# A change to a kernel

A Trainium2 kernel in Tile. Each change is traced through the code before it is run; then its result is given, and at the end why.

## The inputs

From the reference program:

~~~python
D_MODEL = 1024
BATCH = 1
SEQ = 512
DEPTH = 1
NSA_HEADS = 8
NSA_KV_HEADS = 2
NSA_GROUP = NSA_HEADS // NSA_KV_HEADS
NSA_HEAD_DIM = 128
CMP_BLOCK = 32
CMP_STRIDE = 16
CMP_HIDDEN = 256
SEL_BLOCK = 64
SEL_TOPK = 16
WINDOW = 512
NSA_Q_BLOCK = 64
MLA_HEADS = 8
MLA_Q_RANK = 384
MLA_KV_RANK = 256
MLA_NOPE_DIM = 128
MLA_ROPE_DIM = 64
MLA_QK_DIM = MLA_NOPE_DIM + MLA_ROPE_DIM
MLA_V_DIM = 128
MLA_Q_BLOCK = 128
D_FF = 2816
CONV_WIDTH = 3
ROPE_THETA = 10000.0
NORM_EPS = 1e-6
NEG_INF = -1e30
SEL_FORCE = 1e9
W_NSA_Q = NSA_HEADS * NSA_HEAD_DIM
W_NSA_KV = NSA_KV_HEADS * NSA_HEAD_DIM
IN_SPLITS = (W_NSA_Q,
             W_NSA_KV, W_NSA_KV,
             W_NSA_KV, W_NSA_KV,
             W_NSA_KV, W_NSA_KV,
             3 * NSA_HEADS,
             MLA_Q_RANK, MLA_KV_RANK,
             MLA_ROPE_DIM,
             2 * D_MODEL)
IN_WIDTH = sum(IN_SPLITS)
IN_OFFSETS = tuple(int(v) for v in np.cumsum(IN_SPLITS)[:-1])
~~~

The reference program's inputs, by name, type and shape:

~~~text
x: float32 [1, 512, 1024]
c: float32 [1, 1024]
w_ada: float32 [1, 1024, 6144]
b_ada: float32 [1, 6144]
attn_norm: float32 [1, 1024]
ffn_norm: float32 [1, 1024]
w_in: float32 [1, 1024, 5336]
nsa_q_norm: float32 [1, 128]
nsa_kc_norm: float32 [1, 128]
nsa_ks_norm: float32 [1, 128]
nsa_kw_norm: float32 [1, 128]
cmp_k_pe: float32 [1, 32, 128]
cmp_k_w1: float32 [1, 4096, 256]
cmp_k_w2: float32 [1, 256, 128]
cmp_v_pe: float32 [1, 32, 128]
cmp_v_w1: float32 [1, 4096, 256]
cmp_v_w2: float32 [1, 256, 128]
mla_cq_norm: float32 [1, 384]
mla_ckv_norm: float32 [1, 256]
w_uq: float32 [1, 384, 1536]
w_ukv: float32 [1, 256, 2048]
mla_q_norm: float32 [1, 192]
mla_k_norm: float32 [1, 192]
w_o: float32 [1, 1024, 1024]
w_up: float32 [1, 1024, 5632]
w_conv: float32 [1, 3, 5632]
b_conv: float32 [1, 5632]
w_down: float32 [1, 2816, 1024]
~~~

## The kernel

This version passes the check below. Parts that the changes do not touch are left out, as marked.

~~~python
from contextlib import ExitStack
import numpy as np
import concourse.bass as bass
import concourse.tile as tile
from concourse import mybir
from concourse._compat import with_exitstack
from concourse.masks import make_identity
F32 = mybir.dt.float32
F32R = mybir.dt.float32r
BF16 = mybir.dt.bfloat16
AF = mybir.ActivationFunctionType
ALU = mybir.AluOpType
AX = mybir.AxisListType
P = 128
S = 512
D = 1024
NT = S // P
KD = D // P
HD = 128
EPS = 1e-6
NEG = -1e30
DFF = 2816
NF = DFF // P
O_Q, O_KC, O_VC, O_KS, O_VS, O_KW, O_VW = 0, 1024, 1280, 1536, 1792, 2048, 2304
O_NG, O_CQ, O_CKV, O_KR, O_BG = 2560, 2584, 2968, 3224, 3288
QK = 192
TABW = 1793
RD = 64
XS = ((0, 0, 1, 1), (1, 1, 1, 1))
@with_exitstack
def tile_hybrid_layer(
    ctx: ExitStack,
    tc: tile.TileContext,
    x, w_ada, b_ada, w_in, cmp_k_w1, cmp_v_w1, w_uq, w_ukv, w_o, w_up, w_down,
    vec_a, vec_b, vec_c, row_cq, row_ckv, row_g, cmp_w2, tab, rope_c, rope_s,
    out,
    dbg=None,
):
    nc = tc.nc
    vec, act, pool, pe = nc.vector, nc.scalar, nc.gpsimd, nc.tensor
    dma = nc.sync.dma_start
    dma2 = nc.gpsimd.dma_start
    const = ctx.enter_context(tc.tile_pool(name="const", bufs=1))
    big = ctx.enter_context(tc.tile_pool(name="big", bufs=1))
    wp = ctx.enter_context(tc.tile_pool(name="wp", bufs=1))
    pj = ctx.enter_context(tc.tile_pool(name="pj", bufs=1))
    sm = ctx.enter_context(tc.tile_pool(name="sm", bufs=4))
    ps = ctx.enter_context(tc.tile_pool(name="ps", bufs=2, space=bass.MemoryType.PSUM))
    def dump(name, ap):
        if dbg is not None and name in dbg:
            dma2(dbg[name], ap)
    BANKS = {"S": 2, "T": 2, "O": 1, "G": 2, "F": 1}
    def bank(tag):
        return ps.tile([P, 512], F32, name="ps" + tag, tag=tag, bufs=BANKS[tag])
    BIG = {"hT": 16, "U": 8, "KV": 8, "cq": 10, "q": 4, "ml": 12}
    def slot(tag, name, dtype=F32):
        return big.tile([P, 512], dtype, name=name, tag=tag, bufs=BIG[tag])
    def f(ap):
        return ap.bitcast(F32)
    def split(hi, lo, src):
        act.activation(hi, src, AF.Copy)
        vec.tensor_sub(lo, src, f(hi))
    def mm(o, lhsT, rhs, start, stop):
        pe.matmul(o, lhsT, rhs, start=start, stop=stop, skip_group_check=True)
    def mm3(o, ah, al, bh, bl, start, stop):
        mm(o, ah, bh, start, False)
        mm(o, ah, bl, False, False)
        mm(o, al, bh, False, stop)
    def raw_unit():
        return wp.tile([P, 512], F32, name="wr", tag="wr", bufs=5)
    def load_w(segs, k0, kk, raw=None):
        n = sum(g[2] for g in segs)
        assert kk * n <= 512
        raw = raw_unit() if raw is None else raw
        wh = wp.tile([P, 512], F32R, name="wh", tag="wh", bufs=4)
        wl = wp.tile([P, 512], F32R, name="wl", tag="wl", bufs=4)
        rv, hv, lv = (a[:, :kk * n].rearrange("p (k n) -> p k n", k=kk) for a in (raw, wh, wl))
        at = 0
        for src, c0, m in segs:
            dma(rv[:, :, at:at + m],
                src[k0 * P:(k0 + kk) * P, c0:c0 + m].rearrange("(k p) n -> p k n", p=P))
            at += m
        split(wh[:, :kk * n], wl[:, :kk * n], raw[:, :kk * n])
        return hv, lv
    def gemv_step(acc, w, k, init):
        if k == 0 and init:
            vec.tensor_scalar(acc, w, csil[:, 0:1], None, op0=ALU.mult)
        else:
            vec.scalar_tensor_tensor(acc, w, csil[:, k:k + 1], acc, op0=ALU.mult, op1=ALU.add)
    def gemv(acc, c0, init, ks=range(KD)):
        for k in ks:
            w = raw_unit()
            dma(w, w_ada[k * P:(k + 1) * P, c0:c0 + 512])
            gemv_step(acc, w, k, init)
    def rstd(o, ss, n, shape):
        ms = sm.tile(list(shape), F32, name="ms", tag="ms")
        vec.tensor_scalar(ms, ss, 1.0 / n, EPS, op0=ALU.mult, op1=ALU.add)
        nh = neghalf[:shape[0]]
        nh = nh.to_broadcast(list(shape)) if len(shape) == 2 else nh.unsqueeze(2).to_broadcast(list(shape))
        pool.tensor_tensor(o, ms, nh, op=ALU.pow)
    ident = const.tile([P, P], F32, name="ident")
    make_identity(nc, ident)
    identb = const.tile([P, P], BF16, name="identb")
    vec.tensor_copy(identb, ident)
    neghalf = const.tile([P, 1], F32, name="neghalf")
    vec.memset(neghalf, -0.5)
    ones = const.tile([P, P], F32, name="ones")
    vec.memset(ones, 1.0)
    fold = const.tile([P, 64], F32, name="fold")
    vec.tensor_add(fold, ident[:, 0:64], ident[:, 64:128])
    colA = const.tile([P, 64], F32, name="colA")
    colB = const.tile([P, 76], F32, name="colB")
    gcol = const.tile([P, 1], F32, name="gcol")
    qcol = const.tile([P, 1], F32, name="qcol")
    csil = const.tile([P, KD], F32, name="csil")
    cw = const.tile([P, 4, 2 * NF], F32, name="cw")
    pe_t = colB[:, 12:76]
    mA = const.tile([P, KD], F32, name="mA")
    mS = const.tile([P, KD], F32, name="mS")
    fA = const.tile([P, KD], F32, name="fA")
    fS = const.tile([P, KD], F32, name="fS")
    maskb = const.tile([P, P], BF16, name="maskb")
    tabs = const.tile([P, TABW], F32, name="tabs")
    CT, ST = tabs[:, 0:512], tabs[:, 512:1024]
    mC = tabs[:, 1024:1280].rearrange("p (t d) -> p t d", t=NT)
    mSn = tabs[:, 1280:1536].rearrange("p (t d) -> p t d", t=NT)
    maskc = tabs[:, 1536:1664].rearrange("p (t n) -> p t n", t=NT)
    md, rowc = tabs[:, 1664:1792], tabs[:, 1792:1793]
    rowg = const.tile([P, 384], F32, name="rowg")
    g_mk, g_mq = rowg[:, 0:RD], rowg[:, RD:2 * RD]
    g_k = rowg[:, P:3 * P].rearrange("p (a d) -> p a d", a=2)
    gates = const.tile([P, 24, NT], F32, name="gates")
    krr = const.tile([P, NT, RD], F32, name="krr")
    krp = const.tile([P, NT, 2, RD], F32, name="krp")
    pool.memset(krp, 0.0)
    sskr = const.tile([P, NT], F32, name="sskr")
    kch = const.tile([P, 64], F32R, name="kch")
    kcl = const.tile([P, 64], F32R, name="kcl")
    vch = const.tile([32, 2, HD], F32R, name="vch")
    vcl = const.tile([32, 2, HD], F32R, name="vcl")
    hTh, hTl = [], []
    cqT, ckvT = [], []
    def gemm256(segs, post, lhs=None, side=None, per=0):
        lh, ll = lhs or (hTh, hTl)
        bs = [bank("G"), bank("G")]
        for u in range(4):
            wh, wl = load_w(segs, 2 * u, 2)
            for kk in range(2):
                k = 2 * u + kk
                for t in range(NT):
                    ts = slice(t * P, (t + 1) * P)
                    mm3(bs[t // 2][:, (t % 2) * 256:(t % 2 + 1) * 256], lh[k][:, ts], ll[k][:, ts],
                        wh[:, kk, :], wl[:, kk, :], t % 2 == 0 and k == 0, k == KD - 1)
            for _ in range(per):
                next(side, None)
        for th in range(2):
            post(th, bs[th])
    def rope_2x2(b, th, gain, m, name, C_t, S_t):
        qg = pj.tile([P, 512], F32, name=name, tag="qg")
        vec.tensor_mul(qg.rearrange("p (t e) -> p t e", t=m), b.rearrange("p (t e) -> p t e", t=m), gain)
        a1 = pj.tile([P, 512], F32, name="a1", tag="t1")
        a2 = pj.tile([P, 512], F32, name="a2", tag="t2")
        Cv = C_t[:, 2 * th:2 * th + 2, :].unsqueeze(2).to_broadcast([P, 2, 2, HD])
        vec.tensor_tensor(a1.rearrange("p (t h d) -> p t h d", t=2, h=2),
                          qg.rearrange("p (t h d) -> p t h d", t=2, h=2), Cv, op=ALU.mult)
        sv = S_t[:, 2 * th:2 * th + 2, :]
        vec.tensor_tensor(
            a2.rearrange("p (t h x d) -> p t h x d", t=2, h=2, x=2),
            bass.AP(tensor=qg.tensor, offset=qg.offset + 64,
                    ap=[qg.ap[0], [256, 2], [128, 2], [-64, 2], [1, 64]]),
            bass.AP(tensor=sv.tensor, offset=sv.offset, ap=[sv.ap[0], [HD, 2], [0, 2], [64, 2], [1, 64]]),
            op=ALU.mult)
        vec.tensor_add(a1, a1, a2)
        return a1
    def sumsq(b, dst):
        n = b.shape[-1]
        sq = pj.tile([P, QK], F32, name="sq", tag="sqs")
        act.activation(sq[:, 0:n], b, AF.Square, accum_out=dst)
    KV = {}
    def kv_group(g, s1=None, s2=None):
# ... lines 181 to 184 left out
        def post_k(th, b):
            if not tabl:
                for src in (rope_c, rope_s):
                    tt_ = raw_unit().rearrange("p (t d) -> p t d", t=NT)
                    dma(tt_, src)
                    tabl.append(tt_)
            s4 = sm.tile([P, 4], F32, name="s4")
            for i in range(4):
                sumsq(b[:, i * HD:(i + 1) * HD], s4[:, i:i + 1])
            r4 = sm.tile([P, 4], F32, name="r4")
            rstd(r4, s4, HD, [P, 4])
            gk = g_k.rearrange("p a d -> p (a d)")[:, None, :].to_broadcast([P, 2, 256])
            a = rope_2x2(b, th, gk, 2, "kg", tabl[0], tabl[1])
            kn = pj.tile([P, 512], F32, name="kn", tag="qg")
            vec.tensor_mul(kn.rearrange("p (a d) -> p a d", a=4), a.rearrange("p (a d) -> p a d", a=4),
                           r4.unsqueeze(2).to_broadcast([P, 4, HD]))
            tr = bank("F")
            for br in range(2):
# ... lines 203 to 205 left out
            for br in range(2):
                cs = slice(th * 256, (th + 1) * 256)
                split(Kt[br][0][:, cs], Kt[br][1][:, cs], tr[:, br * 256:(br + 1) * 256])
        gemm256([(w_in, O_KS + g * P, P), (w_in, O_KW + g * P, P)], post_k, None, s1, 4 if s1 else 0)
        V = []
        def post_v(th, b):
            vh, vl = slot("KV", f"Vh{th}", F32R), slot("KV", f"Vl{th}", F32R)
            split(vh, vl, b)
            V.append((vh, vl))
        gemm256([(w_in, O_VS + g * P, P), (w_in, O_VW + g * P, P)], post_v, None, s2, 4 if s2 else 0)
        KV[g] = (Kt, V)
    NQ = {}
    def q_head(h):
        b = bank("G")
        for u in range(2):
            wh, wl = load_w([(w_in, O_Q + h * P, P)], 4 * u, 4)
            for kk in range(4):
                k = 4 * u + kk
                mm3(b, wh[:, kk, :], wl[:, kk, :], hTh[k], hTl[k], k == 0, k == KD - 1)
        qg = pj.tile([P, 512], F32, name="qgT", tag="qg")
        act.activation(qg, b, AF.Copy, scale=qcol)
        sq = pj.tile([P, 512], F32, name="sqT", tag="t1")
        act.activation(sq, b, AF.Square)
        sb = bank("F")
        for t in range(NT):
            mm(sb[:, t:t + 1], sq[:, t * P:(t + 1) * P], ones[:, 0:1], True, True)
        rq = sm.tile([P, NT], F32, name="rq", tag="rq")
        rstd(rq, sb[:, 0:NT], HD, [P, NT])
        a2 = pj.tile([P, 512], F32, name="a2", tag="t2")
        vec.tensor_mul(a2[0:64, :], qg[64:128, :], ST[64:128, :])
        vec.tensor_mul(a2[64:128, :], qg[0:64, :], ST[0:64, :])
        a1 = pj.tile([P, 512], F32, name="a1", tag="t1")
        vec.tensor_mul(a1, qg, CT)
        vec.tensor_add(a1, a1, a2)
        qh, ql = slot("q", "qh", F32R), slot("q", "ql", F32R)
        split(qh, ql, a1)
        NQ[h] = (qh, ql, rq)
    MQ = {}
    def mla_q_pair(p):
# ... lines 245 to 247 left out
        ss = sm.tile([P, 2, NT], F32, name="ssm", tag="ssm")
        rq = sm.tile([P, 2, NT], F32, name="rm", tag="rm")
        sl = [load_w([(w_uq, p * 384, 384)], k, 1) for k in range(3)]
        for th in range(2):
            qn = pj.tile([P, 2, 2, HD], F32, name="qn", tag="qn")
            qr = pj.tile([P, 2, 2, RD], F32, name="qr", tag="qr")
            for tt in range(2):
# ... lines 255 to 257 left out
                for k in range(3):
                    wh, wl = sl[k]
                    mm3(b[:, 0:384], cqT[k][0][:, ts], cqT[k][1][:, ts], wh[:, 0, :], wl[:, 0, :],
                        k == 0, k == 2)
                bv = b[:, 0:384].rearrange("p (h e) -> p h e", h=2)
                for h in range(2):
                    sumsq(bv[:, h, :], ss[:, h, t:t + 1])
                act.activation(qn[:, tt], bv[:, :, 0:HD], AF.Copy)
                vec.tensor_mul(qr[:, tt], bv[:, :, HD:QK], g_mq[:, None, :].to_broadcast([P, 2, RD]))
            a1 = pj.tile([P, 512], F32, name="a1", tag="t1")
            a2 = pj.tile([P, 512], F32, name="a2", tag="t2")
            cv = mC[:, 2 * th:2 * th + 2, :].unsqueeze(2).to_broadcast([P, 2, 2, RD])
            vec.tensor_tensor(a1[:, 0:256].rearrange("p (t h d) -> p t h d", t=2, h=2), qr, cv, op=ALU.mult)
            sv = mSn[:, 2 * th:2 * th + 2, :]
            vec.tensor_tensor(
                a2[:, 0:256].rearrange("p (t h x d) -> p t h x d", t=2, h=2, x=2),
                bass.AP(tensor=qr.tensor, offset=qr.offset + 32,
                        ap=[qr.ap[0], [128, 2], [64, 2], [-32, 2], [1, 32]]),
                bass.AP(tensor=sv.tensor, offset=sv.offset, ap=[sv.ap[0], [RD, 2], [0, 2], [32, 2], [1, 32]]),
                op=ALU.mult)
            vec.tensor_add(a1[:, 0:256], a1[:, 0:256], a2[:, 0:256])
            cs = slice(th * 256, (th + 1) * 256)
            tr = bank("F")
            for h in range(2):
                for tt in range(2):
                    pe.transpose(tr[:, (h * 2 + tt) * P:(h * 2 + tt + 1) * P], qn[:, tt, h, :], ident)
            for h in range(2):
                tv = tr[:, h * 256:(h + 1) * 256]
                act.activation(qnh[h][:, cs], tv, AF.Copy, scale=gcol)
                vec.scalar_tensor_tensor(qnl[h][:, cs], tv, gcol, f(qnh[h][:, cs]), op0=ALU.mult, op1=ALU.subtract)
            tr = bank("F")
            for tt in range(2):
                pe.transpose(tr[:, tt * P:(tt + 1) * P], a1[:, tt * P:(tt + 1) * P], ident)
            split(qrh[:, cs], qrl[:, cs], tr[:, 0:256])
        rstd(rq.rearrange("p h t -> p (h t)"), ss.rearrange("p h t -> p (h t)"), QK, [P, 8])
        MQ[p] = (qnh, qnl, qrh, qrl, rq)
    MK = {}
    def mla_kv(h):
        knh, knl = slot("ml", "knh", F32R), slot("ml", "knl", F32R)
        krh, krl = slot("ml", "krh", F32R), slot("ml", "krl", F32R)
        vh, vl = slot("ml", "vh", F32R), slot("ml", "vl", F32R)
        wh, wl = load_w([(w_ukv, h * 256, 256)], 0, 2)
        kraw = pj.tile([P, NT, HD], F32, name="kraw", tag="qn")
        ss = sm.tile([P, NT], F32, name="ssk", tag="ssk")
        for th in range(2):
            b = bank("G")
            for tt in range(2):
                t = 2 * th + tt
                ts = slice(t * P, (t + 1) * P)
                for k in range(2):
                    mm3(b[:, tt * 256:(tt + 1) * 256], ckvT[k][0][:, ts], ckvT[k][1][:, ts], wh[:, k, :], wl[:, k, :],
                        tt == 0 and k == 0, k == 1)
            bv = b.rearrange("p (t e) -> p t e", t=2)
            t2 = slice(2 * th, 2 * th + 2)
# ... lines 312 to 314 left out
            v2 = slice(th * 256, (th + 1) * 256)
            split(vh[:, v2].rearrange("p (t d) -> p t d", t=2), vl[:, v2].rearrange("p (t d) -> p t d", t=2),
                  bv[:, :, HD:256])
        tot = sm.tile([P, NT], F32, name="tot", tag="tot")
        vec.tensor_add(tot, ss, sskr)
        rk = sm.tile([P, NT], F32, name="rk", tag="rk")
        rstd(rk, tot, QK, [P, NT])
        vec.tensor_mul(kraw, kraw, rk.unsqueeze(2).to_broadcast([P, NT, HD]))
        vec.tensor_mul(krp[:, :, h % 2, :], krr, rk.unsqueeze(2).to_broadcast([P, NT, RD]))
        tr = bank("F")
        for t in range(NT):
            pe.transpose(tr[:, t * P:(t + 1) * P], kraw[:, t, :], ident)
        split(knh, knl, tr)
        tr = bank("F")
        for t in range(NT):
            pe.transpose(tr[:, t * P:(t + 1) * P], krp[:, t].rearrange("p a d -> p (a d)"), ident)
        r0 = RD * (h % 2)
        split(krh[r0:r0 + RD, :], krl[r0:r0 + RD, :], tr[r0:r0 + RD, :])
        MK[h] = (knh, knl, krh, krl, vh, vl)
    with tc.tile_pool(name="p1", bufs=1) as p1:
        def p2k(name, dtype=F32):
            return p1.tile([P, 512], dtype, name=name, tag="p2k", bufs=8)
        xt = [[p2k(f"x{t}_{i}") for i in range(2)] for t in range(NT)]
        qs = [slot("q", f"qs{i}") for i in range(4)]
        rowsA = p1.tile([64, P], F32, name="rowsA")
        dma(rowsA, vec_a)
        for t in range(NT):
            for i in range(2):
                dma(xt[t][i], x[t * P:(t + 1) * P, i * 512:(i + 1) * 512])
        tr = bank("T")
        pe.transpose(tr[:, 0:64], rowsA, ident[0:64, 0:64])
        vec.tensor_copy(colA, tr[:, 0:64])
        cth = sm.tile([P, KD], F32, name="cth")
        act.activation(cth, colA[:, 0:8], AF.Tanh, scale=0.5)
        vec.scalar_tensor_tensor(csil, cth, 1.0, colA[:, 0:8], op0=ALU.add, op1=ALU.mult)
        vec.tensor_scalar(csil, csil, 0.5, None, op0=ALU.mult)
        ssh = sm.tile([P, NT, 2], F32, name="ssh")
        ssx = sm.tile([P, NT], F32, name="ssx")
        rsx = sm.tile([P, NT], F32, name="rsx")
        for t in range(NT):
            for i in range(2):
                scr = pj.tile([P, 512], F32, name="scr", tag="qg")
                act.activation(scr, xt[t][i], AF.Square, accum_out=ssh[:, t, i:i + 1])
            if t % 2:
                t2 = slice(t - 1, t + 1)
# ... lines 360 to 362 left out
        def x_half(i):
            for t in range(NT):
                if XS[i][t]:
                    act.activation(xt[t][i], xt[t][i], AF.Copy, scale=rsx[:, t:t + 1])
                else:
                    vec.tensor_scalar(xt[t][i], xt[t][i], rsx[:, t:t + 1], None, op0=ALU.mult)
            for k in range(4 * i, 4 * i + 4):
                tr = bank("T")
                for t in range(NT):
                    pe.transpose(tr[:, t * P:(t + 1) * P], xt[t][i][:, (k % 4) * P:(k % 4 + 1) * P], ident)
                xk = slot("KV", f"xnT{k}")
                act.activation(xk, tr, AF.Copy)
                xnT.append(xk)
        x_half(0)
        ACC = {}
        def mod_acc(j):
            if j % 2 == 0:
                acc = slot("U", "acc")
                for k in range(KD):
                    a = slot("ml", "ada")
                    dma(a.rearrange("p (s n) -> p s n", s=2),
                        w_ada[k * P:(k + 1) * P, 0:2 * D].rearrange("p (s n) -> p s n", s=2)[:, :, j * P:(j + 2) * P])
                    gemv_step(acc, a, k, True)
                for i in range(2):
                    ACC[j + i] = [acc[:, s * 256 + i * P:s * 256 + (i + 1) * P] for s in range(2)]
        def mod_cols(j):
            b = bank("T")
            for s in range(2):
                mm(b[:, s:s + 1], ACC[j][s], ones[:, 0:1], True, True)
            vec.tensor_add(mS[:, j:j + 1], b[:, 0:1], colA[:, 16 + j:17 + j])
            bp = sm.tile([P, 1], F32, name="bp")
            vec.scalar_tensor_tensor(bp, b[:, 1:2], 1.0, colA[:, 24 + j:25 + j], op0=ALU.add, op1=ALU.add)
            vec.tensor_mul(mA[:, j:j + 1], bp, colA[:, 8 + j:9 + j])
        rowsB = p1.tile([76, P], F32, name="rowsB")
        rows2, rows3 = qs[3][0:88, 256:384], qs[3][0:88, 384:512]
        gcq = qs[0][:, 0:384]
        gckv = qs[1][:, 0:256]
        w2kv = qs[2].rearrange("p (a d) -> p a d", a=4)
        late = [(rowsB, vec_b), (gcq, row_cq.to_broadcast([P, 384])), (tabs, tab),
                (gckv, row_ckv.to_broadcast([P, 256])), (rowg, row_g.to_broadcast([P, 384])),
                (w2kv, cmp_w2), (rows2, vec_c[0:88, :]), (rows3, vec_c[88:176, :])]
        def late_load(i):
            for dst, src in late[i:i + 1]:
                tc.keep_in_program_order(dma(dst, src))
        bA = [bank("G"), bank("G"), bank("S"), bank("S")]
        bF = [bank("O"), bank("F"), None]
        wk = {}
        def prep(k):
            mod_acc(k)
            mod_cols(k)
            wk[k] = (load_w([(w_in, O_NG, 408)], k, 1, slot("cq", "wr1")),
                     load_w([(w_in, O_KC, 384)], k, 1, slot("cq", "wr2")))
            late_load(k)
            h = pj.tile([P, 512], F32, name="h", tag="t1")
            act.activation(h, xnT[k], AF.Identity, scale=mA[:, k:k + 1], bias=mS[:, k:k + 1])
            hh, hl = slot("hT", f"hTh{k}", F32R), slot("hT", f"hTl{k}", F32R)
            split(hh, hl, h)
            hTh.append(hh)
            hTl.append(hl)
        prep(0)
        x_half(1)
        for k in range(KD):
            if k + 1 < KD:
                prep(k + 1)
            if k == 0:
                bF[2] = bank("T")
            hh, hl = hTh[k], hTl[k]
            (w1h, w1l), (w2h, w2l) = wk[k]
            st, sp = k == 0, k == KD - 1
            for t in range(NT):
                ts = slice(t * P, (t + 1) * P)
# ... lines 434 to 439 left out
        vec.tensor_copy(colB, tr[:, 0:76])
        vec.tensor_scalar(qcol, colB[:, 11:12], HD ** -0.5, None, op0=ALU.mult)
        vec.tensor_scalar(gcol, colB[:, 9:10], colB[:, 10:11], QK ** -0.5, op0=ALU.mult, op1=ALU.mult)
        gt = p1.tile([P, NT, 24], F32, name="gt")
        cqn, ckvn = [], []
        for t in range(NT):
            b = bA[t]
            act.activation(gt[:, t, :], b[:, 0:24], AF.Tanh, scale=0.5)
            s1 = sm.tile([P, 1], F32, name="s1")
            sq = pj.tile([P, 512], F32, name="sq", tag="t2")
            act.activation(sq[:, 0:384], b[:, 24:408], AF.Square, accum_out=s1)
            r1 = sm.tile([P, 1], F32, name="r1")
            rstd(r1, s1, 384, [P, 1])
            cn = slot("ml", f"cqn{t}")
            vec.scalar_tensor_tensor(cn[:, 0:384], b[:, 24:408], r1, gcq, op0=ALU.mult, op1=ALU.mult)
            cqn.append(cn)
        vec.tensor_scalar(gates.rearrange("p g t -> p t g"), gt, 0.5, 0.5, op0=ALU.mult, op1=ALU.add)
        for h in range(8):
            vec.tensor_mul(gates[:, 3 * h, 0:1], gates[:, 3 * h, 0:1], rowc)
        bB = [bank("G"), bank("G"), bank("S"), bank("S")]
        bV1 = bank("F")
        for k in range(KD):
            wh, wl = load_w([(w_in, O_CKV, 320), (w_in, O_VC + P, P)], k, 1)
            st, sp = k == 0, k == KD - 1
            for t in range(NT):
                ts = slice(t * P, (t + 1) * P)
                mm3(bB[t][:, 0:320], hTh[k][:, ts], hTl[k][:, ts], wh[:, 0, 0:320], wl[:, 0, 0:320], st, sp)
            mm3(bV1, wh[:, 0, 320:448], wl[:, 0, 320:448], hTh[k], hTl[k], st, sp)
        kc, vc = [], []
        for g in range(2):
            b = bF[g]
            a1 = pj.tile([P, 512], F32, name="a1", tag="t1")
            a2 = pj.tile([P, 512], F32, name="a2", tag="t2")
            vec.tensor_mul(a1, b, CT)
            vec.tensor_mul(a2[0:64, :], b[64:128, :], ST[64:128, :])
            vec.tensor_mul(a2[64:128, :], b[0:64, :], ST[0:64, :])
            o = slot("U", f"kc{g}")
            vec.tensor_add(o, a1, a2)
            kc.append(o)
        for g, b in enumerate((bF[2], bV1)):
            o = slot("U", f"vc{g}")
            act.activation(o, b, AF.Copy)
            vc.append(o)
        gkr = g_mk
        for t in range(NT):
            b = bB[t]
            s1 = sm.tile([P, 1], F32, name="s1")
            sq = pj.tile([P, 512], F32, name="sq", tag="t2")
            act.activation(sq[:, 0:256], b[:, 0:256], AF.Square, accum_out=s1)
            act.activation(sq[:, 256:320], b[:, 256:320], AF.Square, accum_out=sskr[:, t:t + 1])
            r1 = sm.tile([P, 1], F32, name="r1")
# ... lines 491 to 502 left out
        vec.tensor_add(krr, k1, k2)
        for src, nk, dst, nm in ((cqn, 3, cqT, "cqT"), (ckvn, 2, ckvT, "ckvT")):
            for k in range(nk):
                tr = bank("F")
                for t in range(NT):
                    pe.transpose(tr[:, t * P:(t + 1) * P], src[t][:, k * P:(k + 1) * P], ident)
                hh, hl = slot("cq", f"{nm}h{k}", F32R), slot("cq", f"{nm}l{k}", F32R)
                split(hh, hl, tr)
                dst.append((hh, hl))
        vec.tensor_scalar(g_mq, g_mq, QK ** -0.5, None, op0=ALU.mult)
        vec.tensor_copy(maskb, md)
        for i, rows in enumerate((rows2, rows3)):
            tr = bank("T")
            pe.transpose(tr[:, 0:88], rows, ident[0:88, 0:88])
            vec.tensor_copy(cw[:, 2 * i:2 * i + 2, :], tr[:, 0:88].rearrange("p (a b) -> p a b", a=2))
        def compress(src, off, w1, w2, done):
            H = bank("O")
            for b in range(2):
                n = 32 - b
                Xs = [p2k("X", F32R).rearrange("p (l m) -> p l m", l=4) for _ in range(4)]
                for g in range(2):
                    tmp = pj.tile([P, 512], F32, name="xtmp", tag="qn")
                    tv = tmp.rearrange("p (l n) -> p l n", l=16)
                    if b:
                        pool.memset(tv[:, :, 31:32], 0.0)
                    sv = src[g].rearrange("p (n l) -> p l n", l=16)[:, :, b:32]
                    pb = pe_t[:, off + 16 * b:off + 16 * b + 16].unsqueeze(2).to_broadcast([P, 16, n])
                    vec.tensor_add(tv[:, :, 0:n], sv, pb)
                    for h in range(4):
                        X = Xs[h]
                        split(X[:, :, g * 32:(g + 1) * 32], X[:, :, 64 + g * 32:64 + (g + 1) * 32],
                              tv[:, h * 4:(h + 1) * 4, :])
                for u in range(8):
                    wh, wl = load_w([(w1, 0, 256)], 16 * b + 2 * u, 2)
                    for l in range(2):
                        ll = 2 * u + l
                        X = Xs[ll // 4][:, ll % 4, :]
                        mm(H[:, 0:256], X, wh[:, l, :], b == 0 and ll == 0, False)
                        mm(H[:, 0:256], X, wl[:, l, :], False, b == 1 and ll == 15)
                    yield
            hs = pj.tile([P, 512], F32, name="hs", tag="qn")
            act.activation(hs[:, 0:256], H[:, 0:256], AF.Copy)
            ht = bank("T")
            for i in range(2):
                mm(ht[:, i * 64:(i + 1) * 64], hs[:, i * P:(i + 1) * P], fold, True, True)
            th = pj.tile([P, 512], F32, name="th", tag="kr")
            act.activation(th[:, 0:128], ht[:, 0:128], AF.Tanh, scale=0.5)
            vec.scalar_tensor_tensor(th[:, 128:256], th[:, 0:128], 1.0, ht[:, 0:128], op0=ALU.add, op1=ALU.mult)
            vec.tensor_scalar(th[:, 256:384], th[:, 128:256], 0.5, None, op0=ALU.mult)
            o = bank("T")
            for g in range(2):
                for i in range(2):
                    mm(o[0:32, g * P:(g + 1) * P], th[:, 256 + i * 64 + g * 32:256 + i * 64 + g * 32 + 32],
                       w2[:, i, :], i == 0, i == 1)
            done(o[0:32, 0:256].rearrange("p (g d) -> p g d", g=2))
        def done_k(o):
            sq = pj.tile([P, 512], F32, name="sqc", tag="qn")
            sqv = sq[0:32, 0:256].rearrange("p (g d) -> p g d", g=2)
            act.activation(sqv, o, AF.Square)
            s2 = sm.tile([32, 2], F32, name="s2c")
            vec.reduce_sum(s2, sqv, axis=AX.X)
            r2 = sm.tile([32, 2], F32, name="r2c")
            rstd(r2, s2, HD, [32, 2])
            kn = pj.tile([P, 512], F32, name="kcn", tag="kr")
            knv = kn[0:32, 0:256].rearrange("p (g d) -> p g d", g=2)
            vec.tensor_mul(knv, o, r2.unsqueeze(2).to_broadcast([32, 2, HD]))
            tr = bank("T")
            for g in range(2):
                pe.transpose(tr[:, g * 32:(g + 1) * 32], knv[:, g, :], ident[0:32, 0:32])
            kt = pj.tile([P, 512], F32, name="kct", tag="kr")
            vec.tensor_scalar(kt[:, 0:64], tr[:, 0:64], colB[:, 8:9], None, op0=ALU.mult)
            split(kch, kcl, kt[:, 0:64])
        def done_v(o):
            split(vch, vcl, o)
        ck = compress(kc, 0, cmp_k_w1, w2kv[:, 0:2, :], done_k)
        cv = compress(vc, 32, cmp_v_w1, w2kv[:, 2:4, :], done_v)
        kv_group(0, ck, cv)
        for _ in ck:
            pass
        for _ in cv:
# ... lines 583 to 589 left out
    def gate_acc(acc, c0, i):
        vec.memset(acc, 0.0)
        dma2(acc[0:1, :], b_ada[0:1, c0 + i * 512:c0 + (i + 1) * 512])
        gemv(acc, c0 + i * 512, False)
    def gate_out(row, acc, i):
        b = bank("F")
        mm(b, ones, acc, True, True)
        act.activation(row[:, i * 512:(i + 1) * 512], b, AF.Copy, scale=0.5)
    BG, UT = {}, {}
    q_head(0)
    with tc.tile_pool(name="p2", bufs=1) as p2:
        def bgate(i):
            b = bank("G")
            for u in range(2):
                wh, wl = load_w([(w_in, O_BG + i * P, P)], 4 * u, 4)
                for kk in range(4):
                    k = 4 * u + kk
                    mm3(b, wh[:, kk, :], wl[:, kk, :], hTh[k], hTl[k], k == 0, k == KD - 1)
            g = p2.tile([P, 512], F32, name="bg", tag="bg", bufs=2)
            act.activation(g, b, AF.Tanh, scale=0.5)
            BG[i] = g
        def pv(O, first, hf, PT, V):
            PTh, PTl = PT
            a = 2 * hf
            c0 = hf * 256
            for j in range(a + 2):
                vh, vl = V(j)
                if j <= a:
                    o, r = O[:, c0:c0 + 256], slice(j * 256, (j + 1) * 256)
                else:
                    o, r = O[:, c0 + P:c0 + 256], slice((a + 1) * 256, (a + 1) * 256 + P)
                mm3(o, vh, vl, PTh[:, r], PTl[:, r], first and j == 0, j == a + 1)
        def half(hf, qk, Kn, V, rq, gate, O, first):
            a = 2 * hf
            nt = ((a + 1) * P, (a + 2) * P)
            off = (0, nt[0])
            Pt = p2.tile([P, 896], F32, name="Pt", tag="Pt", bufs=2)
            nm = sm.tile([P, 2], F32, name="nm", tag="nm")
            Sb = []
            for x2 in range(2):
# ... lines 630 to 632 left out
                for e, (qh, ql, kh, kl) in enumerate(qk):
                    ts = slice(i * P, (i + 1) * P)
                    mm3(b[:, 0:n], qh[:, ts], ql[:, ts], kh[:, 0:n], kl[:, 0:n], e == 0, False)
                mm(b[:, n - P:n], identb, maskb, False, True)
                vec.tensor_reduce(nm[:, x2:x2 + 1], b[:, 0:n], axis=AX.X, op=ALU.max, negate=True)
                Sb.append(b)
            nb = sm.tile([P, 2], F32, name="nb", tag="nb")
            vec.tensor_mul(nb, nm, rq[:, a:a + 2])
            sums = sm.tile([P, 2], F32, name="sums", tag="sums")
            for x2 in range(2):
                i = a + x2
                act.activation(Pt[:, off[x2]:off[x2] + nt[x2]], Sb[x2][:, 0:nt[x2]], AF.Exp,
                               bias=nb[:, x2:x2 + 1], scale=rq[:, i:i + 1], accum_out=sums[:, x2:x2 + 1])
            r = sm.tile([P, 2], F32, name="r", tag="r")
            vec.reciprocal(r, sums)
            for x2 in range(2):
                v = Pt[:, off[x2]:off[x2] + nt[x2]]
                if gate is None:
                    vec.tensor_scalar(v, v, r[:, x2:x2 + 1], None, op0=ALU.mult)
                else:
                    vec.tensor_scalar(v, v, r[:, x2:x2 + 1], gate[:, a + x2:a + x2 + 1], op0=ALU.mult, op1=ALU.mult)
            blocks = []
            for j in range(a + 2):
                for x2 in range(2):
                    if j <= a + x2:
                        blocks.append(off[x2] + j * P)
            PTh = p2.tile([P, 896], F32R, name="PTh", tag="PTh", bufs=2)
            PTl = p2.tile([P, 896], F32R, name="PTl", tag="PTl", bufs=2)
            for b0 in range(0, len(blocks), 4):
# ... lines 662 to 665 left out
                cs = slice(b0 * P, (b0 + len(bl)) * P)
                split(PTh[:, cs], PTl[:, cs], tr[:, 0:len(bl) * P])
            pv(O, first, hf, (PTh, PTl), V)
        def cmp_lane(h, qh, ql, rq, O):
# ... lines 670 to 676 left out
            sc = sm.tile([P, NT, 32], F32, name="sc", tag="sc", bufs=1)
            vec.tensor_add(sc, bv, maskc)
            nm = sm.tile([P, NT], F32, name="nmc", tag="nmc")
            vec.tensor_reduce(nm, sc, axis=AX.X, op=ALU.max, negate=True)
            nb = sm.tile([P, NT], F32, name="nbc", tag="nbc")
            vec.tensor_mul(nb, nm, rq)
            sums = sm.tile([P, NT], F32, name="sumc", tag="sumc")
            pc = sm.tile([P, NT, 32], F32, name="pc", tag="pc", bufs=1)
# ... lines 685 to 687 left out
            r = sm.tile([P, NT], F32, name="rc", tag="rc")
            vec.reciprocal(r, sums)
            vec.tensor_mul(r, r, gates[:, 3 * h, :])
            vec.tensor_mul(pc, pc, r.unsqueeze(2).to_broadcast([P, NT, 32]))
            tr = bank("T")
            for i in range(NT):
                pe.transpose(tr[0:32, i * P:(i + 1) * P], pc[:, i, :], ident)
            pth = p2.tile([P, 896], F32R, name="pth", tag="PTh", bufs=2)[0:32, 0:512]
            ptl = p2.tile([P, 896], F32R, name="ptl", tag="PTl", bufs=2)[0:32, 0:512]
            split(pth, ptl, tr[0:32, :])
            mm3(O, vch[:, g, :], vcl[:, g, :], pth, ptl, True, False)
        def nsa_head(h):
            qh, ql, rq = NQ[h]
            Kt, V = KV[h // 4]
            O = bank("O")
            cmp_lane(h, qh, ql, rq, O)
            for hf in range(2):
                for br in range(2):
                    kh, kl = Kt[br]
                    def vf(j, br=br):
                        s = slice((j % 2) * 256 + br * P, (j % 2) * 256 + (br + 1) * P)
                        return V[j // 2][0][:, s], V[j // 2][1][:, s]
                    half(hf, [(qh, ql, kh, kl)], None, vf, rq, gates[:, 3 * h + 1 + br, :], O, False)
            return O
        def mla_head(h):
            qnh, qnl, qrh, qrl, rq = MQ[h // 2]
            knh, knl, krh, krl, vh, vl = MK[h]
            rs = slice(RD * (h % 2), RD * (h % 2) + RD)
            O = bank("O")
            for hf in range(2):
                half(hf, [(qnh[h % 2], qnl[h % 2], knh, knl), (qrh[rs], qrl[rs], krh[rs], krl[rs])], None,
                     lambda j: (vh[:, j * P:(j + 1) * P], vl[:, j * P:(j + 1) * P]), rq[:, h % 2, :], None, O,
                     hf == 0)
            return O
        def gemv_cols(acc, c0, dst, plus1):
            bcols = bank("F")
            for i in range(4):
                mm(bcols[:, i:i + 1], acc[:, i * P:(i + 1) * P], ones[:, 0:1], True, True)
            bc = colA[:, 16 + c0 // P:20 + c0 // P]
            if plus1:
                vec.scalar_tensor_tensor(dst, bcols[:, 0:4], 1.0, bc, op0=ALU.add, op1=ALU.add)
            else:
                vec.tensor_add(dst, bcols[:, 0:4], bc)
        def comb_a(h, Oa):
            u = slot("U", f"u{h}")
            vec.scalar_tensor_tensor(u, BG[h], 1.0, Oa, op0=ALU.add, op1=ALU.mult)
            return u
        def comb_b(h, u, Ob):
            t2 = pj.tile([P, 512], F32, name="c2", tag="kr")
            vec.scalar_tensor_tensor(t2, BG[8 + h], 1.0, Ob, op0=ALU.add, op1=ALU.mult)
            vec.tensor_add(u, u, t2)
            UT[h] = u
        ga = const.tile([P, D], F32, name="ga", tag="grow")
        for h in range(8):
# ... lines 742 to 746 left out
            bgate(h)
            if h < 7 and h != 3:
                q_head(h + 1)
            bgate(8 + h)
# ... lines 751 to 756 left out
            if h < 6:
                acc = p2.tile([P, 512], F32, name="acc2", tag="acc2")
                if h < 4:
                    c0, dst = ((3 * D, fS), (4 * D, fA))[h // 2]
                    c0 += (h % 2) * 512
                    gemv(acc, c0, True)
                    gemv_cols(acc, c0, dst[:, 4 * (h % 2):4 * (h % 2) + 4], h >= 2)
                else:
                    gate_acc(acc, 2 * D, h - 4)
# ... lines 766 to 769 left out
    with tc.tile_pool(name="p3", bufs=1) as p3:
        uh, ul = [], []
        for h in range(8):
            tg = "cq" if h < 5 else "KV"
            a, b = slot(tg, f"uh{h}", F32R), slot(tg, f"ul{h}", F32R)
            split(a, b, UT[h])
            uh.append(a)
            ul.append(b)
        x2 = p3.tile([P, NT, D], F32, name="x2")
        for t in range(NT):
            dma2(x2[:, t, :], x[t * P:(t + 1) * P, :])
        h2h = [slot("hT", f"h2h{k}", F32R) for k in range(KD)]
        h2l = [slot("hT", f"h2l{k}", F32R) for k in range(KD)]
        def norm2(th):
            xn = []
            for tt in range(2):
                t = 2 * th + tt
                hv = [p3.tile([P, 512], F32, name="xn", tag="xn", bufs=4) for _ in range(2)]
                s2 = sm.tile([P, 2], F32, name="s2")
                for i in range(2):
                    act.activation(hv[i], x2[:, t, i * 512:(i + 1) * 512], AF.Square, accum_out=s2[:, i:i + 1])
                s1 = sm.tile([P, 1], F32, name="s1")
                vec.tensor_add(s1, s2[:, 0:1], s2[:, 1:2])
                r1 = sm.tile([P, 1], F32, name="r1")
                rstd(r1, s1, D, [P, 1])
                for i in range(2):
                    vec.tensor_scalar(hv[i], x2[:, t, i * 512:(i + 1) * 512], r1, None, op0=ALU.mult)
                xn.append(hv)
            cs = slice(th * 256, (th + 1) * 256)
            for k2 in range(4):
# ... lines 800 to 804 left out
                hf = pj.tile([P, 512], F32, name="hf", tag="t2")
                for kk in range(2):
                    k = 2 * k2 + kk
                    hs = slice(kk * 256, (kk + 1) * 256)
                    vec.tensor_scalar(hf[:, hs], tr[:, hs], fA[:, k:k + 1], fS[:, k:k + 1], op0=ALU.mult, op1=ALU.add)
                    split(h2h[k][:, cs], h2l[k][:, cs], hf[:, hs])
        for th in range(2):
            for nb in range(4):
# ... lines 813 to 823 left out
                y = pj.tile([P, 512], F32, name="y", tag="t1")
# ... lines 825 to 832 left out
        gf = const.tile([P, D], F32, name="gf", tag="grow")
        for i in range(NF):
# ... lines 835 to 847 left out
            for half_, (b, ws) in enumerate(ff):
                j = half_ * NF + i
                v = p3.tile([P, 512], F32, name="cv", tag="xn", bufs=4)
# ... lines 851 to 856 left out
            th = pj.tile([P, 512], F32, name="sg", tag="t1")
# ... lines 858 to 862 left out
            else:
                ah = pj.tile([P, 512], F32R, name="axh", tag="qg")
                al = pj.tile([P, 512], F32R, name="axl", tag="kr")
            split(ah, al, th)
            aT.append((ah, al))
            if i in (4, 10):
                acc = p3.tile([P, 512], F32, name="acc3", tag="acc3")
                gate_acc(acc, 5 * D, i // 6)
                gate_out(gf, acc, i // 6)
        for nh in range(2):
# ... lines 873 to 880 left out
            for t in range(NT):
                y = pj.tile([P, 512], F32, name="yo", tag=("t1", "t2")[t % 2])
# ... lines 883 to 887 left out
    def cs(dim):
        half = dim // 2
        inv = (10000.0 ** (-np.arange(half, dtype=np.float64) * 2.0 / dim)).astype(np.float32)
        ang = (pos[:, None] * inv[None, :]).astype(np.float64)
        return np.cos(ang).astype(np.float32), np.sin(ang).astype(np.float32)
    def tok(a):
        return np.ascontiguousarray(a.reshape(NT, P, -1).transpose(1, 0, 2))
# ... lines 895 to 914 left out
_ORDER = ['x', 'w_ada', 'b_ada', 'w_in', 'cmp_k_w1', 'cmp_v_w1', 'w_uq', 'w_ukv', 'w_o', 'w_up', 'w_down',
# ... lines 916 to 918 left out
    def rows(*names):
        return np.concatenate([g[n].reshape(-1, P) for n in names], 0)
# ... lines 921 to 935 left out
def kernel(**inputs):
# ... lines 937 to 940 left out
    for name, a in _arrays(inputs).items():
        arrays[f"in_{name}_dram"] = a
        args.append(nc.dram_tensor(f"in_{name}_dram", a.shape, mybir.dt.from_np(a.dtype), kind="ExternalInput").ap())
    args.append(nc.dram_tensor("out_0_dram", (S, D), F32, kind="ExternalOutput").ap())
# ... lines 945 to 949 left out
~~~

## The check

Each version is built for the chip and then run in the instruction-level simulator with its race detector on. The run must end, and the outputs must be finite and agree with the reference within bounds. A version can fail by a data race, a semaphore race, a deadlock, NaN or inf, wrong values, a read of memory that it has not written, or a refusal by the build. The simulator fills memory that was never written with NaN and refuses most reads of bytes that still belong to an earlier tile. Tile gives a tile its slot at its first write; tiles of one tag take their slots in the order in which the code first writes them, while other ready work may be reordered; a deadlock over slots is found when the kernel is built.

## Change 1, to the kernel above

~~~diff
--- before.py
+++ after.py
@@ -26,6 +26,7 @@
 QK = 192
 TABW = 1793
 RD = 64
+LL = (0, 0, 0, 0, 0, 0, 0, 1, 2, 4, 5, 6, 7, 8, 8, 8, 8)
 XS = ((0, 0, 1, 1), (1, 1, 1, 1))
 @with_exitstack
 def tile_hybrid_layer(
@@ -402,7 +403,7 @@
                 (gckv, row_ckv.to_broadcast([P, 256])), (rowg, row_g.to_broadcast([P, 384])),
                 (w2kv, cmp_w2), (rows2, vec_c[0:88, :]), (rows3, vec_c[88:176, :])]
         def late_load(i):
-            for dst, src in late[i:i + 1]:
+            for dst, src in late[LL[i]:LL[i + 1]]:
                 tc.keep_in_program_order(dma(dst, src))
         bA = [bank("G"), bank("G"), bank("S"), bank("S")]
         bF = [bank("O"), bank("F"), None]
@@ -460,6 +461,7 @@
         bV1 = bank("F")
         for k in range(KD):
             wh, wl = load_w([(w_in, O_CKV, 320), (w_in, O_VC + P, P)], k, 1)
+            late_load(KD + k)
             st, sp = k == 0, k == KD - 1
             for t in range(NT):
                 ts = slice(t * P, (t + 1) * P)
~~~

### Trace

1. Hunks in order.
   - Hunk 1 adds the tuple `LL`, 17 entries at indices 0 to 16.
   - Hunk 2 changes the slice in `late_load` from `late[i:i + 1]` to `late[LL[i]:LL[i + 1]]`. It touches the targets `rowsB`, `gcq` (qs[0]), `tabs`, `gckv` (qs[1]), `rowg`, `w2kv` (qs[2]), and `rows2` and `rows3` (qs[3]).
   - Hunk 3 adds `late_load(KD + k)` after `load_w` in the `bB` loop. It uses the sync DMA queue and adds no PSUM bank, tile or hand-written semaphore.

2. Is the index range sound? `prep(k)` calls `late_load(0..7)`, and the new line calls `late_load(8..15)`. The largest index is `LL[16]`, which exists.
   - i = 0 to 5: slices [0:0], nothing loaded.
   - i = 6: [0:1], `rowsB`.
   - i = 7: [1:2], `gcq`.
   - i = 8: [2:4], `tabs` and `gckv`.
   - i = 9: `rowg`; i = 10: `w2kv`; i = 11: `rows2`; i = 12: `rows3`.
   - i = 13 to 15: [8:8], nothing.
   
   All eight entries are issued once, in their old order. The range closes on these numbers.

3. Do the "q" slots still go in the same order? The tag has 4 buffers, and `qs[0]` to `qs[3]` are first written by `gcq`, `gckv`, `w2kv` and `rows2`, in that sequence both before and after. The next "q" tiles are the `qh`/`ql` of `q_head(0)`, whose printed call comes after the p1 block. No slot cycle arises here.

4. Is `rowsB` written before its read? `prep(6)` runs inside trip k = 5 of the main loop, so its DMA precedes the end of that loop. Its transpose is among the left-out lines 434 to 439, just before `vec.tensor_copy(colB, tr[:, 0:76])`, which follows the loop. The write is earlier in program order, so Tile can attach the dependency.

5. Is `gcq` written before its read? `prep(7)` runs in trip k = 6. The first printed reader is `vec.scalar_tensor_tensor(cn[:, 0:384], b[:, 24:408], r1, gcq, ...)`, after the loop. This closes.

6. Who writes `tabs` before its first read? The only printed write is `(tabs, tab)`, now at i = 8. That call is `late_load(KD + 0)`, on the first trip of the `bB` loop. The views over `tabs` are CT, ST, mC, mSn, maskc, md and rowc.
   - CT and ST are read in the `kc` loop, `vec.tensor_mul(a1, b, CT)`, after the `bB` loop.
   - `md` is read by `vec.tensor_copy(maskb, md)`, later still.
   - `maskc`, `mC` and `mSn` are read in the attention helpers, also later.
   - `rowc` is `tabs[:, 1792:1793]`. It is read by `vec.tensor_mul(gates[:, 3 * h, 0:1], gates[:, 3 * h, 0:1], rowc)`, for h = 0 to 7.
   
   That last loop stands before `bB = [bank("G"), ...]`, and so before `late_load(8)`. Under the old slice, `late_load(2)` in `prep(2)` had filled `tabs` long before.

7. Could scheduling put the DMA ahead of those reads? Tile derives dependencies from the order in which code accesses the tile. The eight reads precede the DMA in that order, so the DMA becomes a later overwrite that must wait for the readers. `tc.keep_in_program_order` adds nothing that would move it up. With h = 0, column 1792 of `tabs` has no earlier writer: `tabs` is its own tile in `const` with `bufs=1`, and no memset covers it. The read therefore finds no written bytes. Had it gone through, NaN would enter `gates[:, 0, 0]` and then the compressed lane through `vec.tensor_mul(r, r, gates[:, 3 * h, :])`.

8. Remaining targets.
   - `gckv` (i = 8) has its readers after the `bB` loop, in part in left-out lines 491 to 502; the printed order permits it.
   - `rowg` (i = 9) is first read through `g_mk` and `g_mq` after the loop.
   - `w2kv` (i = 10) is read in `compress`, run from `kv_group(0, ck, cv)` and the loops over `ck` and `cv` after it.
   - `rows2` and `rows3` (i = 11, 12) are transposed after `maskb`.
   
   All are written earlier than read.

9. Queue and legality: the moved DMAs are the same sync transfers with the same shapes. None touches PSUM, which the Trainium skill's PSUM page says DMA cannot reach. The neighbours on that queue are `load_w` transfers with separate destinations.

10. Forecast: the one fault is the read of `rowc` before any write of `tabs`. It is certain on every schedule, since the write follows the reads in code order. It should be met as a read of unwritten memory, ahead of the NaN it would spread. A refusal by the builder for a tile read without a write is the lesser alternative.

Verdict before the run: it reads memory that it has not written, or goes out of bounds (chance of passing: 3 in 100).

### Result

The version read memory that it had not written, or went out of bounds.

~~~text
RuntimeError: Attempt to read data for sbuf tensor tabs_97 (id: 22) accessed memory that's uninitialized
~~~

## Trying a fix

Steps 6 and 7 found it. `tabs_97` is the tile `tabs`, read through `rowc` before its only printed write at i = 8. The ninth number of `LL`, `LL[8]` = 2, must be 3, so that `prep(7)` loads `tabs` and the other loads keep their places.

~~~diff
--- before.py
+++ after.py
@@ -27,5 +27,5 @@
 TABW = 1793
 RD = 64
-LL = (0, 0, 0, 0, 0, 0, 0, 1, 2, 4, 5, 6, 7, 8, 8, 8, 8)
+LL = (0, 0, 0, 0, 0, 0, 0, 1, 3, 4, 5, 6, 7, 8, 8, 8, 8)
 XS = ((0, 0, 1, 1), (1, 1, 1, 1))
 @with_exitstack
~~~

Now i = 7 takes [1:3], `gcq` and `tabs`, and i = 8 takes [3:4], `gckv`. All eight entries are still issued once and in order, and the write of `tabs` precedes the `rowc` loop. No tile, slot or bank is added, and the "q" tiles keep their order of first writes. The remaining risk is a reader of `gckv` or a later target in a left-out line ahead of its load, which the first fault could have hidden. Chance of passing: 93 in 100.

The patched version passed the check.

The pass confirms that loading `tabs` in `prep(7)` feeds the `rowc` reads, and that no reader of `gckv` or of a later target in the left-out lines stops the run; the patched version was not run on a chip. This cures the fault. It gives up only the deferral of `tabs` into the `bB` loop. The `rowc` loop could instead move below the first trip of that loop, which is untested.

## Why change 1 failed

The deciding rule comes from the code and the check: Tile takes dependencies from code order, so a load written after a read cannot feed it, and here, with no earlier write of `tabs`, the simulator refuses the read.

In the kernel before the change, `late[i:i + 1]` loaded `tabs` in `prep(2)`, ahead of the gates loop.

A chip would multiply eight gate columns by whatever that column of SBUF held; by the code, that is harm (not run).

The trace in hindsight. Step 6 decided it: it listed each view of `tabs` and found `rowc` read before `late_load(8)`, and step 7 showed that no scheduling could bring the load forward. The recounted slices, the 17 entries and the trips of `prep(6)` and `prep(7)` agree with the code. The result settles step 10's doubt whether the builder would refuse this read of `tabs` ahead of its write: the version was built, and the simulator stopped it. The NaN of step 7 was not reached. Steps 4 and 8 leaned on left-out lines for the transpose of `rowsB` and the `gckv` readers; step 8 puts those readers only in part in left-out lines, but none of them is printed. The message says nothing on either, but the patched version, which leaves both loads where the change put them, passed.

To carry over. When a load is deferred to a later point, list every view cut from the target tile and find the first read of each in code order; here a one-column view, `rowc`, was read before the loop to which the change had moved the load.
